# A change to a kernel

A Trainium2 kernel in Tile. Each change is traced through the code before it is run; then its result is given, and at the end why.

## The inputs

From the reference program:

~~~python
D_MODEL = 1024
BATCH = 1
SEQ = 1024
DEPTH = 1
HEAD_DIM = 64
N_HEADS_DIL = 8
N_HEADS_SB = 8
D_DIL = N_HEADS_DIL * HEAD_DIM
D_SB = N_HEADS_SB * HEAD_DIM
D_MIX = D_DIL + D_SB
DILATION_PATTERNS = ((128, 1), (512, 4), (2048, 16))
SB_BLOCK = 128
N_GROUPS = 4
EXPERTS_PER_GROUP = 8
N_EXPERTS = N_GROUPS * EXPERTS_PER_GROUP
TOP_K = 2
D_FF_EXPERT = D_MODEL // 2
MOE_BLOCK = 128
NORM_EPS = 1e-6
kernel_name = "hymba_dilated_stickbreak_hmoe_block"
_drawn_inputs = setup_inputs
def setup_inputs(seed: int = 0) -> dict:
    key = jax.random.key(seed)
    ks = jax.random.split(key, 16)
    d = D_MODEL
    def nrm(k, shape, std):
        return jax.random.normal(k, shape, jnp.float32) * std
    return {
        "x": nrm(ks[0], (BATCH, SEQ, d), 1.0),
        "c": nrm(ks[1], (BATCH, d), 1.0),
        "w_ada": nrm(ks[2], (DEPTH, d, 6 * d), 0.5 * d ** -0.5),
        "b_ada": nrm(ks[3], (DEPTH, 6 * d), 0.02),
        "g_mix": 1.0 + nrm(ks[4], (DEPTH, d), 0.02),
        "w_in": nrm(ks[5], (DEPTH, d, 3 * D_MIX), d ** -0.5),
        "g_dil_out": 1.0 + nrm(ks[6], (DEPTH, D_DIL), 0.02),
        "g_sb_out": 1.0 + nrm(ks[7], (DEPTH, D_SB), 0.02),
        "w_out": nrm(ks[8], (DEPTH, D_MIX, d), D_MIX ** -0.5),
        "g_ffn": 1.0 + nrm(ks[9], (DEPTH, d), 0.02),
        "w_group": nrm(ks[10], (DEPTH, d, N_GROUPS), d ** -0.5),
        "w_expert": nrm(ks[11], (DEPTH, d, N_EXPERTS), d ** -0.5),
        "w_gate": nrm(ks[12], (DEPTH, N_EXPERTS, d, D_FF_EXPERT), d ** -0.5),
        "w_up": nrm(ks[13], (DEPTH, N_EXPERTS, d, D_FF_EXPERT), d ** -0.5),
        "w_down": nrm(ks[14], (DEPTH, N_EXPERTS, D_FF_EXPERT, d), D_FF_EXPERT ** -0.5),
        "g_final": 1.0 + nrm(ks[15], (d,), 0.02),
    }
def setup_inputs(seed=0):
    import zlib
    import numpy as np
    out = dict(_drawn_inputs(seed))
    spreads = {}
    factors = {'g_mix': 6.093, 'g_dil_out': 8.0, 'g_sb_out': 8.0, 'g_ffn': 6.319, 'g_final': 2.863}
    for name, (base, spread) in spreads.items():
        noise = np.random.default_rng([zlib.crc32(name.encode()), seed]).standard_normal(out[name].shape)
        drawn = base * np.exp(spread * noise) if base else spread * noise
        out[name] = __import__('jax').numpy.asarray(drawn.astype(out[name].dtype))
    for name, factor in factors.items():
        out[name] = (out[name] * factor).astype(out[name].dtype)
    return out
~~~

## The kernel

This version passes the check below. Parts that the changes do not touch are left out, as marked.

~~~python
import numpy as np
import concourse.bass as bass
import concourse.bacc as bacc
import concourse.tile as tile
from concourse import mybir
from concourse.bass_utils import run_bass_kernel_spmd
F32 = mybir.dt.float32
F32R = mybir.dt.float32r
BF16 = mybir.dt.bfloat16
I32 = mybir.dt.int32
U32 = mybir.dt.uint32
AF = mybir.ActivationFunctionType
ALU = mybir.AluOpType
AX = mybir.AxisListType
PSUM = bass.MemoryType.PSUM
DRAM = bass.MemoryType.DRAM
T = 1024
D = 1024
KT = 8
NE = 32
CAP = 96
EPS = 1e-6
NSLOT = 49
ROW = 1028
BIG = 1.0e30
L7 = 3
LAG = 2
OSP = 24
LDS = [10, 11, 12, 13, 14, 15, 18, 24, 30, 36, 36]
PACE = 3
VADD = 2
XA, TA, DA = 6, 4, 5
LLX = 36
SLX = 4
LT = 24
PLO = ()
class Units:
    def __init__(self, items=()):
        self.items = [i if isinstance(i, tuple) else (i, 1, None) for i in items]
        self.total = sum(i[1] for i in self.items)
        self.spent = 0
    def upto(self, frac):
        while self.items and self.spent + self.items[0][1] / 2 <= frac * self.total:
            fn, cost, ready = self.items[0]
            if ready is not None and not ready():
                return
            self.items.pop(0)
            self.spent += cost
            fn()
    def take(self, n):
        for _ in range(n):
            fn, cost, _ = self.items.pop(0)
            self.spent += cost
            fn()
    def rest(self):
        self.take(len(self.items))
def build(nc, tc, I, out, cap=CAP):
    from contextlib import ExitStack
    ctx = ExitStack()
    pool = lambda name, bufs, **kw: ctx.enter_context(tc.tile_pool(name=name, bufs=bufs, **kw))
    cp = pool("const", 1)
    up = pool("u", NSLOT)
    sp = pool("small", 2)
    pS = pool("psS", 2, space=PSUM)
    pB = pool("psB", 4, space=PSUM)
    dp = pool("dram", 1, space=DRAM)
    V, A, G, PE = nc.vector, nc.scalar, nc.gpsimd, nc.tensor
    GATE = [0]
    def load(dst, src):
        d = nc.sync.dma_start(dst, src)
        if not GATE[0]:
            return
        queue_after(d, act_now())
    def act_now():
        return next(i for i in reversed(nc.cur_bb.bb.instructions) if i.engine == mybir.EngineType.Activation)
    def queue_after(d, ins):
        tc.add_manual_dep(d.ins, ins.name, mybir.DependencyInfo(
            mybir.DependencyClass.Sync, mybir.DependencyReason.DATA), reason="order of transfers")
    def slot(name, dt=F32):
        return up.tile([128, ROW], dt, name=name, tag="u")[:, :1024]
    def bank(name, shape=(128, 512)):
        return pB.tile(list(shape), F32, name=name, tag="b")
    def wide(name):
        return pS.tile([128, 1024], F32, name=name, tag="S")
    def f32(ap):
        return ap.bitcast(F32)
    ident = cp.tile([128, 128], F32, name="ident")
    identb = cp.tile([128, 128], BF16, name="identb")
    negb = cp.tile([128, 128], BF16, name="negb")
    trib = cp.tile([128, 128], BF16, name="trib")
    onesb = cp.tile([128, 128], BF16, name="onesb")
    ones = cp.tile([128, 128], F32, name="ones")
    iot = cp.tile([128, NE], F32, name="iot")
    tid = cp.tile([128, KT], I32, name="tid")
    cols = cp.tile([128, 80], F32, name="cols")
    wr = cp.tile([128, KT, 36], F32, name="wr")
    eps = cp.tile([128, 1], F32, name="eps")
    nc.sync.dma_start(cols, I["cols"])
    nc.sync.dma_start(ident, I["ident"])
    G.memset(eps, EPS)
    G.memset(ones, 1.0)
    G.memset(onesb, 1.0)
    modc = cp.tile([128, 48], F32, name="modc")
    amix = cp.tile([128, KT], F32, name="amix")
    affn = cp.tile([128, KT], F32, name="affn")
    b_ada = cols[:, 0:48]
    g_mix, g_ffn = cols[:, 48:56], cols[:, 56:64]
    g_out = cols[:, 64:72]
    def rsqrt(dst, ss, n, scale):
        t = sp.tile([128, 4, n], F32, name="rs", tag="rs%d" % n)
        v, h, u, q = (t[:, i] for i in range(4))
        V.tensor_scalar(v, ss, scale, EPS, op0=ALU.mult, op1=ALU.add)
        V.tensor_scalar(q.bitcast(I32), v.bitcast(I32), -0.5, 1597463007.0, op0=ALU.mult, op1=ALU.add)
        V.tensor_scalar(h, v, -0.5, None, op0=ALU.mult)
        for i in range(3):
            if n == 1:
                V.scalar_tensor_tensor(u, q, h, q, op0=ALU.mult, op1=ALU.mult)
            else:
                V.tensor_mul(u, q, q)
                V.tensor_mul(u, u, h)
            V.scalar_tensor_tensor(dst if i == 2 else q, u, 1.5, q, op0=ALU.add, op1=ALU.mult)
    mod3 = modc.rearrange("p (v k) -> p v k", v=6)
    bad3 = b_ada.rearrange("p (v k) -> p v k", v=6)
# ... lines 124 to 126 left out
    for k in range(KT):
        t = slot(f"xT{k}")
        nc.sync.dma_start(t, I["xT"][k * 128:(k + 1) * 128, :])
        xT.append(t)
    sc = slot("sc")
    A.activation(sc, cb, AF.Silu)
    def ada(v, k):
        w = slot(f"wada{v}_{k}")
        r = v * 1024 + k * 128
        load(w, I["w_adaT"][r:r + 128, :])
        return w
    def ada_red(w, v, k):
        V.tensor_tensor_reduce(w, w, sc, op0=ALU.mult, op1=ALU.add, scale=1.0, scalar=0.0,
                               accum_out=modc[:, v * 8 + k:v * 8 + k + 1])
    def load_wqk(i):
        raw = slot(f"wqk{i}")
        load(raw, I["wqk"][i])
        return raw
    def load_wv(m, s):
        raw = slot(f"wv{m}_{s}")
        load(raw, I["wv"][m, :, s * 1024:(s + 1) * 1024])
        return raw
    wa, wraw = {}, {}
    for k in range(KT):
        wa[k] = (ada(1, k), ada(0, k))
        if k == 0:
            wraw[0], wraw[1], wraw[2] = load_wqk(0), load_wqk(1), load_wv(0, 0)
        elif k == 2:
            wraw[3] = load_wv(0, 1)
    sq = [slot("xsq0")] + [slot(f"xsq{k}") for k in range(1, KT)]
# ... lines 157 to 163 left out
    def mod_k(k):
        ada_red(wa[k][0], 1, k)
        ada_red(wa[k][1], 0, k)
        V.tensor_add(mod3[:, 0:2, k], mod3[:, 0:2, k], bad3[:, 0:2, k])
        V.scalar_tensor_tensor(amix[:, k:k + 1], modc[:, 8 + k:9 + k], 1.0, g_mix[:, k:k + 1],
                               op0=ALU.add, op1=ALU.mult)
    mod_k(0)
    rx = cp.tile([128, KT], F32, name="rx")
    rsqrt(rx, ssx, KT, 1.0 / D)
    Rps = wide("Rps")
    dgs = slot("dgs")
    for k in range(KT):
        dg = dgs[:, k * 128:(k + 1) * 128]
        V.tensor_scalar_mul(dg, ident, rx[:, k:k + 1])
        PE.matmul(Rps[:, k * 128:(k + 1) * 128], ones, dg, start=True, stop=True)
    wsp = {}
    for i in range(4):
        hi, lo = slot(f"w0_{i}h", F32R), slot(f"w0_{i}l", F32R)
        if i == 3:
            Rb = slot("Rb")
            A.activation(Rb, Rps, AF.Copy)
        A.activation(hi, wraw[i], AF.Copy)
        (G if i > 1 else V).tensor_sub(lo, wraw[i], f32(hi))
        wsp[i] = [w.rearrange("p (k c) -> p k c", k=KT if i < 2 else 4) for w in (hi, lo)]
    hh, hl = [], []
    pw = [wide("pj0"), wide("pj1")]
    pb = [bank(f"pj{i}") for i in range(4)]
    acc = dp.tile([T, D], F32, name="acc")
    rows = dp.tile([4, 1024], F32, name="rows")
    def ada_units():
        us = []
        st = {}
        def fetch(v, k):
            st[v, k] = ada(v, k)
        def red(v, k):
            ada_red(st[v, k], v, k)
        order = [(v, k) for v in (2, 4, 3, 5) for k in range(KT)]
        for i, (v, k) in enumerate(order):
            us.append(lambda v=v, k=k: (fetch(v, k), red(v, k)))
        def fin():
            V.tensor_add(modc[:, 16:48], modc[:, 16:48], b_ada[:, 16:48])
            V.scalar_tensor_tensor(affn, modc[:, 32:40], 1.0, g_ffn, op0=ALU.add, op1=ALU.mult)
            for i, src in enumerate((modc[:, 16:24], affn, modc[:, 24:32], modc[:, 40:48])):
                nc.sync.dma_start(rows[i].rearrange("(k p) -> p k", p=128), src)
        us.append(fin)
        return us
    def split(raw, name, hi=A, lo=V):
        h = slot(name + "h", F32R)
        l = slot(name + "l", F32R)
        (A.copy if hi is A else hi.tensor_copy)(h, raw)
        lo.tensor_sub(l, raw, f32(h))
        return h, l
    QK, evacs = {}, []
    def flush():
        for fn in evacs:
            fn()
        evacs.clear()
    def qk_alloc(p, which):
        if which == 0:
            QK[p] = dict(sa=slot(f"sa{p}", F32R), sb=slot(f"sb{p}", F32R))
        else:
            QK[p].update(ka=slot(f"ka{p}", F32R), kb=slot(f"kb{p}", F32R), kl=slot(f"kl{p}", F32R))
    def qk_evac(p, which, c, ps):
        t = QK[p]
        if which == 0:
            A.activation(t["sa"][0:64, c], ps[0:64], AF.Copy)
            A.activation(t["sb"][64:128, c], ps[64:128], AF.Copy)
            V.tensor_sub(t["sa"][64:128, c], ps[0:64], f32(t["sa"][0:64, c]))
            V.tensor_sub(t["sb"][0:64, c], ps[64:128], f32(t["sb"][64:128, c]))
        else:
            A.activation(t["ka"][0:64, c], ps[0:64], AF.Copy)
            A.activation(t["kb"][64:128, c], ps[64:128], AF.Copy)
            A.activation(t["ka"][64:128, c], ps[0:64], AF.Copy)
            A.activation(t["kb"][0:64, c], ps[64:128], AF.Copy)
            V.tensor_sub(t["kl"][0:64, c], ps[0:64], f32(t["ka"][0:64, c]))
            V.tensor_sub(t["kl"][64:128, c], ps[64:128], f32(t["kb"][64:128, c]))
    def qk_units(p):
        st = {}
        def fetch(which):
            st["raw", which] = load_wqk(2 * p + which)
        def prep(which):
            hi, lo = split(st.pop(("raw", which)), f"w{which}{p}")
            st[which] = (hi.rearrange("p (k c) -> p k c", k=KT), lo.rearrange("p (k c) -> p k c", k=KT))
        def mm(which, half, k0):
            if k0 == 0:
                if half == 0:
                    qk_alloc(p, which)
                st["ps"] = bank(f"pj{p}_{which}_{half}")
            ps = st["ps"]
            hi, lo = st[which]
            c = slice(half * 512, half * 512 + 512)
            for k in (k0, k0 + 1):
                PE.matmul(ps, hi[:, k, :], hh[k][:, c], start=(k == 0), stop=False)
                PE.matmul(ps, hi[:, k, :], hl[k][:, c], start=False, stop=False)
                PE.matmul(ps, lo[:, k, :], hh[k][:, c], start=False, stop=(k == KT - 1))
            if k0 == 6:
                evacs.append(lambda: qk_evac(p, which, c, ps))
        out = []
        for which in (0, 1):
            ms = [(lambda w=which, h=h, k=k0: mm(w, h, k)) for h in (0, 1) for k0 in (0, 2, 4, 6)]
            out.append((lambda w=which: fetch(w), lambda w=which: prep(w), ms))
        return out
    VV = {}
    def v_units(m):
        st = {}
        def fetch():
            for s in (0, 1):
                st["raw", s] = load_wv(m, s)
        def prep():
            for s in (0, 1):
                hi, lo = split(st.pop(("raw", s)), f"wv{m}_{s}", hi=V)
                st["h", s] = hi.rearrange("p (k c) -> p k c", k=4)
                st["l", s] = lo.rearrange("p (k c) -> p k c", k=4)
        def mm(tt, k0):
            if k0 == 0:
                if tt == 0:
                    VV[m] = [slot(f"v{m}_{s}").rearrange("p (t c) -> p t c", t=4) for s in (0, 1)]
                st["ps"] = bank(f"pv{m}_{tt}", (128, 256))
            ps = st["ps"]
            c = slice(tt * 128, tt * 128 + 128)
            for k in range(k0, k0 + 4):
                wh, wl = st["h", k // 4][:, k % 4], st["l", k // 4][:, k % 4]
                PE.matmul(ps, hh[k][:, c], wh, start=(k == 0), stop=False)
                PE.matmul(ps, hh[k][:, c], wl, start=False, stop=False)
                PE.matmul(ps, hl[k][:, c], wh, start=False, stop=(k == KT - 1))
            if k0 == 4:
                A.activation(VV[m][tt // 4][:, tt % 4], ps, AF.Copy)
        return [(fetch, prep, [(lambda t=tt, k=k0: mm(t, k)) for tt in range(KT) for k0 in (0, 4)])]
    oT_dram = dp.tile([4, 128, 4, 256], F32, name="oT_dram")
    osum = {}
    OT, OG, r_out, Bt = {}, {}, {}, {}
    ready = set()
    S, P, PT = {}, {}, {}
    def info(s):
        p, i = divmod(s, 16)
        if p == KT - 1:
            return p, 2 * (3 - i // 4) + i % 4 // 2, i % 2, False
        return p, i // 2, i % 2, p < 4
    def load_bias(p):
        for hd in (0, 1):
            Bt[p, hd] = slot(f"B{p}_{hd}")
            load(Bt[p, hd], I["bias"][2 * p + hd])
    def qk(s_):
        p, qb, hd, dil = info(s_)
        t = QK[p]
        L = T - 128 * qb
        s = wide(f"S{s_}")
        S[s_] = s
        q = slice(qb * 128, qb * 128 + 128)
        sq, kk = (t["sa"], t["ka"]) if hd == 0 else (t["sb"], t["kb"])
        r = slice(0, 64) if hd == 0 else slice(64, 128)
        for c0 in range(0, L, 512):
            n = min(512, L - c0)
            kc = slice(qb * 128 + c0, qb * 128 + c0 + n)
            o = s[:, c0:c0 + n]
            last = dil or c0 > 0
            PE.matmul(o, sq[:, q], kk[:, kc], start=True, stop=False)
            PE.matmul(o, sq[r, q], t["kl"][r, kc], start=False, stop=last)
            if not last:
                PE.matmul(s[:, 0:128], identb, negb, start=False, stop=True)
    def soft_a(s_):
        p, qb, hd, dil = info(s_)
        L = T - 128 * qb
        s = S.pop(s_)[:, :L]
        e = slot(f"P{s_}")
        P[s_] = [e]
        if dil:
            e = e[:, :L]
            st = sp.tile([128, 4], F32, name=f"st{s_}", tag="st", bufs=4)
            V.tensor_tensor_reduce(e, s, Bt[p, hd][:, :L], op0=ALU.add, op1=ALU.min, scale=-0.125,
                                   scalar=BIG, accum_out=st[:, 0:1])
            A.activation(e, e, AF.Exp, bias=st[:, 0:1], scale=-1.0, accum_out=st[:, 2:3])
            P[s_].append(st)
        else:
            k = slot(f"K{s_}")
            A.activation(k[:, :L], s, AF.Sigmoid, scale=-0.125)
            A.activation(e[:, :L], s, AF.Sigmoid, scale=0.125)
            P[s_].append(k)
    def soft_b(s_):
        p, qb, hd, dil = info(s_)
        L = T - 128 * qb
        b, k = P[s_]
        if dil:
            V.reciprocal(k[:, 3:4], k[:, 2:3])
            V.tensor_scalar_mul(b[:, :L], b[:, :L], k[:, 3:4])
        else:
            V.tensor_tensor_scan(k[:, :L], k[:, :L], k[:, :L], 1.0, op0=ALU.mult, op1=ALU.bypass)
            V.tensor_mul(b[:, 1:L], b[:, 1:L], k[:, 0:L - 1])
    def trans(s_):
        p, qb, hd, dil = info(s_)
        g, qo = qb // 2, qb % 2
        nj = KT - 2 * g
        if qo == 0:
            PT[p, g, hd] = [slot(f"PT{s_}_{x}").rearrange("p (j q) -> p j q", j=4)
                            for x in range((nj + 3) // 4)]
        e = P.pop(s_)[0]
        for x in range((nj + 3) // 4):
            j0, j1 = max(4 * x, qo), min(4 * x + 4, nj)
            if j1 <= j0:
                continue
            tp = bank(f"tp{s_}_{x}").rearrange("p (j q) -> p j q", j=4)
            for jl in range(j0, j1):
                PE.transpose(tp[:, jl - 4 * x, :], e[:, (jl - qo) * 128:(jl - qo) * 128 + 128], ident)
            dst = PT[p, g, hd][x][:, j0 - 4 * x:j1 - 4 * x, qo * 128:qo * 128 + 128]
            if dil or (s_ + x) % 4 == 0:
                A.activation(dst, tp[:, j0 - 4 * x:j1 - 4 * x, :], AF.Copy)
            else:
                V.tensor_copy(dst, tp[:, j0 - 4 * x:j1 - 4 * x, :])
    def pv(p, g):
        nj = KT - 2 * g
        ps = bank(f"o{p}_{g}", (128, 256))
        if p >= 4:
            if p == 4:
                OG[g] = slot(f"og{g}").rearrange("p (i q) -> p i q", i=4)
            dst = OG[g][:, p - 4]
        else:
            if g == 0:
                OT[p] = slot(f"oT{p}").rearrange("p (g q) -> p g q", g=4)
            dst = OT[p][:, g]
        order = list(range(1, nj)) + [0]
        pt = [PT.pop((p, g, hd)) for hd in (0, 1)]
        for n, jl in enumerate(order):
            j = 2 * g + jl
            w = 256 if jl else 128
            for hd in (0, 1):
                c = (p % 2) * 128 + hd * 64
                PE.matmul(ps[hd * 64:hd * 64 + 64, 0:w], VV[p // 2][j // 4][:, j % 4, c:c + 64],
                          pt[hd][jl // 4][:, jl % 4, 0:w],
                          start=(n == 0), stop=(n == nj - 1))
        A.activation(dst, ps, AF.Copy)
        squares(p, g, dst)
        if p == 7:
            split_o(1, g, OG.pop(g), slice(3, 4))()
        elif p < 4 and g == 3:
            nc.sync.dma_start(oT_dram.rearrange("g r i q -> r i g q")[:, p], OT.pop(p))
    def squares(p, g, src):
        grp = p // 4
        if p % 4 == 0 and grp not in osum:
            osum[grp] = slot(f"osum{grp}").rearrange("p (g q) -> p g q", g=4)
        if p % 4 == 0:
            G.tensor_mul(osum[grp][:, g], src, src)
        else:
            sq = sp.tile([128, 256], F32, name=f"osq{p}_{g}", tag="osq", bufs=1)
            G.tensor_mul(sq, src, src)
            G.tensor_add(osum[grp][:, g], osum[grp][:, g], sq)
    for grp in (0, 1):
        r_out[grp] = cp.tile([128, KT], F32, name=f"r_out{grp}")
    def norm_tiles(grp, t0, t1):
        ss = bank(f"sso{grp}_{t0}", (128, KT))
        for tt in range(t0, t1):
            PE.matmul(ss[:, tt:tt + 1], osum[grp][:, tt // 2, tt % 2 * 128:tt % 2 * 128 + 128], ones[:, 0:1],
                      start=True, stop=True)
        rsqrt(r_out[grp][:, t0:t1], ss[:, t0:t1], t1 - t0, 1.0 / 512)
    bc = {}
    WO, OS, X1 = {}, {}, {}
    def load_bc(i, name):
        bc[name] = slot("bc_" + name)
        load(bc[name], rows[i:i + 1, :].broadcast_to([128, 1024]))
    def load_wo(k):
        WO[k] = slot(f"wo{k}")
        load(WO[k], I["w_out"][k * 128:(k + 1) * 128, :])
    def gate_wo(k, eng):
        eng.tensor_mul(WO[k], WO[k], bc["gate"])
    def split_wo(k):
        raw = WO[k]
        hi, lo = WO[k] = (slot(f"wo{k}h", F32R), slot(f"wo{k}l", F32R))
        A.activation(hi, raw, AF.Copy, scale=g_out[:, k:k + 1])
        return lambda: V.scalar_tensor_tensor(lo, raw, g_out[:, k:k + 1], f32(hi), op0=ALU.mult, op1=ALU.subtract)
    OS = {}
    def load_o(g):
        OT["d", g] = slot(f"oTr{g}").rearrange("p (i q) -> p i q", i=4)
        load(OT["d", g], oT_dram[g])
    def split_o(grp, g, raw, part=slice(0, 4)):
        if (grp, g) not in OS:
            OS[grp, g] = tuple(slot(f"o{grp}{g}{n}", F32R).rearrange("p (i q) -> p i q", i=4) for n in "hl")
        hi, lo = OS[grp, g]
        A.activation(hi[:, part], raw[:, part], AF.Copy)
        return lambda: V.tensor_sub(lo[:, part], raw[:, part], f32(hi[:, part]))
    def load_x1(tt, src):
        X1[tt] = slot(f"x1_{tt}")
        load(X1[tt], src[tt * 128:tt * 128 + 128, :])
    def out_mm(grp, tt, h):
        g, c = tt // 2, slice(tt % 2 * 128, tt % 2 * 128 + 128)
        n = slice(h * 512, h * 512 + 512)
        o = bank(f"op{grp}_{tt}_{h}")
        oh, ol = OS[grp, g]
        for i in range(4):
# ... lines 451 to 453 left out
            PE.matmul(o, ol[:, i, c], wh[:, n], start=False, stop=(i == 3))
        if grp == 1 and tt % 2 == 0 and h == 0:
            norm_tiles(1, tt, tt + 2)
        V.scalar_tensor_tensor(X1[tt][:, n], o, r_out[grp][:, tt:tt + 1], X1[tt][:, n],
                               op0=ALU.mult, op1=ALU.add)
    def x1_store(tt):
        nc.sync.dma_start(acc[tt * 128:tt * 128 + 128, :], X1.pop(tt))
    TL = [6, 7, 4, 5, 2, 3, 0, 1]
    def out_units():
        us = []
        put = lambda f, cost=0: us.append((f, cost, None))
        low = {}
        def start():
            GATE[0] = 1
            load_bc(0, "gate")
            for k in range(4):
                load_wo(k)
            load_o(3)
            load_o(2)
            for tt in TL[:2]:
                load_x1(tt, I["x"])
        def wsplit(k):
            low["w", k] = split_wo(k)
        def osplit(g):
            low["o", g] = split_o(0, g, OT.pop(("d", g)))
        put(start)
        put(lambda: None, 2)
        put(lambda: gate_wo(0, V))
        put(lambda: gate_wo(1, G))
        put(lambda: osplit(3))
        put(lambda: (wsplit(0), gate_wo(2, V)), 1)
        put(lambda: (low.pop(("o", 3))(), low.pop(("w", 0))(), wsplit(1), gate_wo(3, G)), 1)
        put(lambda: (low.pop(("w", 1))(), wsplit(2)), 1)
        put(lambda: (low.pop(("w", 2))(), wsplit(3)), 1)
        put(lambda: low.pop(("w", 3))())
        for n, tt in enumerate(TL):
            k, g = 4 + n // 2, tt // 2
            put(lambda t=tt: out_mm(0, t, 0), 2)
            if n + 2 < KT:
                put(lambda t=TL[n + 2]: load_x1(t, I["x"]))
            if n % 2 == 0:
                put(lambda k=k: load_wo(k))
                if g > 0:
                    put(lambda g=g: osplit(g - 1))
            else:
                put(lambda k=k: gate_wo(k, G))
                if g > 1:
                    put(lambda g=g: load_o(g - 2))
            put(lambda t=tt: out_mm(0, t, 1), 2)
            if n % 2 == 0:
                if g > 0:
                    put(lambda g=g: low.pop(("o", g - 1))())
                if k > 4:
                    put(lambda k=k: low.pop(("w", k - 1))())
            else:
                put(lambda k=k: wsplit(k))
            put(lambda t=tt: x1_store(t))
        put(lambda: low.pop(("w", 7))())
        return us
    h2d = dp.tile([T, ROW], F32, name="h2d")
    lst = dp.tile([cap * NE, 1], I32, name="lst")
    ini = cp.tile([cap, NE], I32, name="ini")
    G.memset(ini, 4095)
    nc.sync.dma_start(lst.rearrange("(s e) c -> s (e c)", e=NE), ini)
    csum = cp.tile([128, NE], BF16, name="csum")
    G.memset(csum, 0.0)
    wov = cp.tile([128, NE, KT], F32, name="wov")
    lg8s = [cp.tile([128, 8], F32, name=f"lg8_{i}") for i in (0, 1)]
    for t8 in lg8s:
        G.memset(t8, -BIG)
    R = {}
    scat = []
    def small(tt, shape, name, dt=F32):
        return sp.tile([128] + list(shape), dt, name=f"{name}{tt}", tag=name)
    def route0(tt):
        h2 = H2.pop(tt)
        h2T = slot(f"h2T_{tt}")
        for x in (0, 1):
            tp = bank(f"h2p{tt}_{x}")
            for i in range(4):
                k = 4 * x + i
                PE.transpose(tp[:, i * 128:(i + 1) * 128], h2[:, k * 128:(k + 1) * 128], ident)
            A.activation(h2T[:, x * 512:(x + 1) * 512], tp, AF.Copy)
        R[tt] = h2T
    def logits(tt):
        h2T = R[tt]
        lt = bank(f"lt{tt}", (36, 128))
        for k in range(KT):
            PE.matmul(lt, wr[:, k, :], h2T[:, k * 128:(k + 1) * 128], start=(k == 0), stop=(k == KT - 1))
        lts = h2T[:36, 0:128]
        A.activation(lts, lt, AF.Copy)
        R[tt] = lts
    def route1(tt):
# ... lines 547 to 557 left out
        V.tensor_tensor(lge.rearrange("p (g e) -> p g e", g=4), lp[:, 4:36].rearrange("p (g e) -> p g e", g=4),
                        pen.unsqueeze(2).broadcast_to([128, 4, 8]), op=ALU.add)
        me, ie, ief = z([8], "me"), z([8], "ie", U32), z([2], "ief")
        V.max(out=me, in_=lge)
# ... lines 562 to 564 left out
        V.tensor_scalar(o1, iot, ief[:, 0:1], None, op0=ALU.is_equal)
        V.scalar_tensor_tensor(cc, iot, ief[:, 1:2], o1, op0=ALU.is_equal, op1=ALU.add)
        V.tensor_scalar(o2, iot, ief[:, 1:2], None, op0=ALU.is_equal)
        nm, eg, sg, e2 = z([2], "nm"), z([4], "eg"), z([1], "sg"), z([1], "e2")
# ... lines 569 to 573 left out
    def route2(tt):
# ... lines 575 to 580 left out
        rk, j1 = z([2], "rk"), z([NE], "j1")
        V.tensor_tensor_reduce(j1, o1, rp, op0=ALU.mult, op1=ALU.add, scale=1.0, scalar=0.0,
                               accum_out=rk[:, 0:1])
        V.tensor_tensor_reduce(j1, o2, rp, op0=ALU.mult, op1=ALU.add, scale=1.0, scalar=0.0,
                               accum_out=rk[:, 1:2])
        ov, ds_, di = z([2], "ov"), z([2], "ds"), z([2], "di", I32)
        V.tensor_scalar(ov, rk, float(cap), 1.0e6, op0=ALU.is_ge, op1=ALU.mult)
        V.scalar_tensor_tensor(ds_, rk, float(NE), ief, op0=ALU.mult, op1=ALU.add)
        V.tensor_add(di, ds_, ov)
        V.tensor_add(csum, csum, cc)
        for c in (0, 1):
# ... lines 592 to 594 left out
            for p in scat:
                tc.declare_no_dep(g.ins, p, reason="each place is taken once")
            scat.append(g.ins)
        r["rk"] = rk
    def route3(tt):
# ... lines 600 to 619 left out
    def norm2(tt):
        c = slice(tt * 128, tt * 128 + 128)
        x1 = X1.pop(tt)
        nc.sync.dma_start(acc[c, :], x1)
        h2 = slot(f"h2_{tt}")
        ss2 = sp.tile([128, 2], F32, name=f"ss2_{tt}", tag="ss2")
        r2 = sp.tile([128, 1], F32, name=f"r2_{tt}", tag="r2")
        for h in (0, 1):
            n = slice(h * 512, h * 512 + 512)
            A.activation(h2[:, n], x1[:, n], AF.Square, accum_out=ss2[:, h:h + 1])
        H2[tt] = (x1, h2, ss2, r2)
    def norm2b(tt, late):
        c = slice(tt * 128, tt * 128 + 128)
        x1, h2, ss2, r2 = H2[tt]
        V.tensor_add(ss2[:, 0:1], ss2[:, 0:1], ss2[:, 1:2])
        rsqrt(r2, ss2[:, 0:1], 1, 1.0 / D)
        for h in (0, 1):
            n = slice(h * 512, h * 512 + 512)
            V.scalar_tensor_tensor(h2[:, n], x1[:, n], r2, bc["a"][:, n], op0=ALU.mult, op1=ALU.mult)
            (V if late or h < VADD else G).tensor_add(h2[:, n], h2[:, n], bc["sh"][:, n])
        nc.sync.dma_start(h2d[c, 0:1024], h2)
        H2[tt] = h2
    EW, ES, XE, ST = {}, {}, {}, {}
    fetched = []
    order = [("G", 0, k) for k in range(KT)]
    order.insert(XA, ("X", 1, 0))
    for e in range(NE):
        nxt = [("G", e + 1, k) for k in range(KT)] if e + 1 < NE else []
        if e + 2 < NE:
            nxt.insert(XA, ("X", e + 2, 0))
        order += nxt[:TA] + [("T", e, 0)] + nxt[TA:DA] + [("D", e, f) for f in range(4)] + [("Y", e, 0)] + nxt[DA:]
    wseq = [o for o in order if o[0] in "GD"]
    wpos = {o: n for n, o in enumerate(wseq)}
    loaded, splitted, after = [0], [0], [None]
    def load_to(n):
        while loaded[0] < min(n, len(wseq)):
            kind, e, i = wseq[loaded[0]]
            c = i if kind == "G" else KT + i
            w = slot(f"ew{e}_{c}")
            d = nc.sync.dma_start(w, I["we"][e, :, c * 1024:(c + 1) * 1024])
            if after[0] is None:
                queue_after(d, act_now())
                if len(fetched) >= PACE:
                    queue_after(d, fetched[-PACE])
                fetched.append(d.ins)
            else:
                queue_after(d, after[0])
            EW[kind, e, i] = w
            loaded[0] += 1
    def split_to(n):
        while splitted[0] < min(n, len(wseq)):
            o = wseq[splitted[0]]
            ES[o] = split(EW.pop(o), "es%s%d_%d" % o, lo=G if splitted[0] % 12 in PLO else V)
            splitted[0] += 1
    PRE = [0]
    def end_units():
        p0 = lambda f: (f, 0, None)
        us = [p0(lambda: (load_bc(1, "a"), load_bc(2, "sh"), load_x1(TL[0], acc), load_x1(TL[1], acc)))]
        for n in range(KT + 3):
            rdy = (lambda g=TL[n] // 2: g in ready) if n < KT else None
            if n < KT:
                us.append((lambda t=TL[n]: out_mm(1, t, 0), 2, rdy))
                if n + 2 < KT:
                    us.append(p0(lambda t=TL[n + 2]: load_x1(t, acc)))
            if 1 <= n <= KT:
                us.append(p0(lambda t=TL[n - 1], n=n: norm2b(t, n >= KT - 1)))
            if 2 <= n < KT + 2:
                us.append((lambda t=TL[n - 2]: logits(t), 1, None))
            if n < KT:
                us.append((lambda t=TL[n]: (out_mm(1, t, 1), norm2(t)), 2, None))
            if 2 <= n < KT + 2:
                us.append(p0(lambda t=TL[n - 2]: route1(t)))
            if 1 <= n <= KT:
                us.append((lambda t=TL[n - 1]: route0(t), 0.5, None))
            if n >= 3:
                us.append(p0(lambda t=TL[n - 3]: route2(t)))
                us.append(p0(lambda t=TL[n - 3]: route3(t)))
            us.append(p0(lambda n=n: load_to(LOADS[n])))
        return us
    LOADS = LDS
    jobs = {0: qk_units(1), 1: qk_units(2) + v_units(1), 2: qk_units(3), 3: qk_units(4) + v_units(2),
            4: qk_units(5), 5: qk_units(6) + v_units(3), 6: qk_units(7), 7: []}
    flat = [(p, j) for p in range(KT) for j in jobs[p]]
    work = {p: [] for p in range(KT)}
    seq = []
    for n, (p, (fetch, prep, ms)) in enumerate(flat):
        seq.append((p, fetch, prep, ms))
    for n, (p, fetch, prep, ms) in enumerate(seq):
        items = list(ms)
        h = len(items) // 2
        if n + 1 < len(seq):
            items.insert(h, seq[n + 1][2])
        if n + 2 < len(seq):
            items.insert(1, seq[n + 2][1])
        work[p] += items
    for k in range(KT):
        a = slot(f"hh{k}", F32R)
        b = slot(f"hl{k}", F32R)
        (V if k == 0 else G).tensor_mul(xT[k], xT[k], Rb)
        V.tensor_scalar(xT[k], xT[k], amix[:, k:k + 1], modc[:, k:k + 1], op0=ALU.mult, op1=ALU.add)
        A.activation(a, xT[k], AF.Copy)
        if k + 1 < KT:
            mod_k(k + 1)
        V.tensor_sub(b, xT[k], f32(a))
        if k == 4:
            seq[0][1]()
            seq[1][1]()
            load_bias(0)
        if k == 6:
            seq[0][2]()
        hh.append(a)
        hl.append(b)
        for i in (0, 1):
            hi, lo = wsp[i]
            for half in (0, 1):
                c = slice(half * 512, half * 512 + 512)
                ps = pw[i][:, c]
                PE.matmul(ps, hi[:, k, :], a[:, c], start=(k == 0), stop=False)
                PE.matmul(ps, lo[:, k, :], a[:, c], start=False, stop=False)
                PE.matmul(ps, hi[:, k, :], b[:, c], start=False, stop=(k == KT - 1))
        wh, wl = (w[:, k % 4] for w in wsp[2 + k // 4])
        for tt in range(KT):
            c = slice(tt * 128, tt * 128 + 128)
            ps = pb[tt // 2][:, (tt % 2) * 256:(tt % 2) * 256 + 256]
            PE.matmul(ps, a[:, c], wh, start=(k == 0 and tt % 2 == 0), stop=False)
            PE.matmul(ps, a[:, c], wl, start=False, stop=False)
            PE.matmul(ps, b[:, c], wh, start=False, stop=(k == KT - 1 and tt % 2 == 1))
    au = ada_units()
    for i, u in enumerate(au):
        work[i // 11].insert(3 * (i % 11) + 2, u)
    ou = out_units()
    OSPLIT = OSP
    work[6] += ou[:OSPLIT]
    work[7] = ou[OSPLIT:] + end_units()
    nc.sync.dma_start(wr, I["wr"])
    cst = slot("cst")
    nc.sync.dma_start(cst[:, 0:256], I["masks"])
    V.tensor_copy(negb, cst[:, 0:128])
    V.tensor_copy(trib, cst[:, 128:256])
    V.tensor_copy(identb, ident)
    G.iota(iot, pattern=[[1, NE]], base=0, channel_multiplier=0, allow_small_or_imprecise_dtypes=True)
    G.iota(tid, pattern=[[128, KT]], base=0, channel_multiplier=1)
    VV[0] = [slot(f"v0_{s_}").rearrange("p (t c) -> p t c", t=4) for s_ in (0, 1)]
    for i in range(4):
        (V.tensor_copy if i % 2 else A.copy)(VV[0][i // 2][:, 2 * (i % 2):2 * (i % 2) + 2],
                                             pb[i].rearrange("p (t c) -> p t c", t=2))
    for which in (0, 1):
        qk_alloc(0, which)
        for half in (0, 1):
            c = slice(half * 512, half * 512 + 512)
            qk_evac(0, which, c, pw[which][:, c])
    units = Units(work[0])
    units.take(5)
    NS = 128
    pend, last, fresh, late = list(range(NS)), [], set(), []
    for s_ in range(NS + L7 + 1):
        if s_ < NS:
            p, i = divmod(s_, 16)
            wgt = [0.35 + (T - 128 * info(16 * p + j)[1]) / 1024 for j in range(16)]
            tot = sum(wgt)
            if i == 0 and p:
                units.rest()
                flush()
                units = Units(work[p])
            if i == 0 and p < 3:
                load_bias(p + 1)
            qk(s_)
            soft_a(s_)
        if 1 <= s_ <= NS:
            soft_b(s_ - 1)
        flush()
        if s_ < NS:
            units.upto((sum(wgt[:i]) + 0.5 * wgt[i]) / tot)
        ready.update(fresh)
        fresh.clear()
        todo = [t for t in pend if t <= s_ - (L7 if t >= 112 else LAG)]
        for fn in late:
            fn()
        late.clear()
        for t in todo:
            trans(t)
            pend.remove(t)
            pp, qb, hd, dil = info(t)
            if pp == 7 and qb % 2 == 1 and hd == 0:
                late.append(split_o(1, qb // 2, OG[qb // 2], slice(0, 3)))
        if s_ < NS:
            units.upto(sum(wgt[:i + 1]) / tot)
        else:
            units.upto(1.0)
        for t in last:
            pp, qb, hd, dil = info(t)
            if qb % 2 == 1 and hd == 1:
                pv(pp, qb // 2)
                if pp == 7:
                    fresh.add(qb // 2)
        last = todo
        if s_ == 64 + 8:
            norm_tiles(0, 0, KT)
    ready.update(fresh)
    units.rest()
    load_bc(3, "gate2")
    ls = cp.tile([cap, NE], I32, name="ls")
    G.dma_start(ls, lst.rearrange("(s e) c -> s (e c)", e=NE))
    def load_x(e):
        xe = up.tile([128, ROW], F32, name=f"xe{e}", tag="u")
        G.memset(xe[:cap], 0.0)
        g = G.indirect_dma_start(out=xe[:cap], out_offset=None, in_=h2d[:],
                                 in_offset=bass.IndirectOffsetOnAxis(ap=ls[:, e:e + 1], axis=0),
                                 bounds_check=T - 1, oob_is_err=False)
        XE[e] = xe
        if e == 1:
            after[0] = g.ins
    def xpose(e):
        xe = XE.pop(e)
        xh, xl = slot(f"xh{e}", F32R), slot(f"xl{e}", F32R)
        xh = xh[:, :KT * cap].rearrange("p (k t) -> p k t", k=KT)
        xl = xl[:, :KT * cap].rearrange("p (k t) -> p k t", k=KT)
        for s in (0, 1):
            tp = bank(f"xp{e}_{s}", (128, 4, cap))
            for i in range(4):
                k = 4 * s + i
                PE.transpose(tp[:, i, :], xe[:cap, k * 128:(k + 1) * 128], ident[:cap, :cap])
            A.activation(xh[:, 4 * s:4 * s + 4], tp, AF.Copy)
            V.tensor_sub(xl[:, 4 * s:4 * s + 4], tp, f32(xh[:, 4 * s:4 * s + 4]))
        wt = sp.tile([cap, 1], F32, name=f"wt{e}", tag="wt", bufs=3)
        G.tensor_scalar(wt, xe[:cap, 1026:1027], float(e), xe[:cap, 1025:1026], op0=ALU.is_equal, op1=ALU.mult)
        G.tensor_add(wt, wt, xe[:cap, 1024:1025])
        ST[e] = dict(xh=xh, xl=xl, wt=wt)
    def mm3(ps, ah, al, o, i, n):
        hi, lo = ES.pop(o)
        for a, w, first, last in ((ah, hi, i == 0, False), (ah, lo, False, False), (al, hi, False, i == n - 1)):
            for c in (0, 512):
                PE.matmul(ps[:cap, c:c + 512], a[:, i, :], w[:, c:c + 512], start=first, stop=last)
    def gate_up(e, k):
        st = ST[e]
        if k == 0:
            st["gu"] = wide(f"gu{e}")
        mm3(st["gu"], st["xh"], st["xl"], ("G", e, k), k, KT)
        if k == KT - 1:
            ps = st.pop("gu")
            act = slot(f"act{e}")
            A.activation(act[:cap, 0:512], ps[:cap, 0:512], AF.Silu)
            V.tensor_mul(act[:cap, 0:512], act[:cap, 0:512], ps[:cap, 512:1024])
            st["act"] = act
    def act_t(e):
        st = ST[e]
        act = st.pop("act")
        at = slot(f"at{e}", F32R)
        st["ah"] = at[:, 0:4 * cap].rearrange("p (k t) -> p k t", k=4)
        st["al"] = at[:, 512:512 + 4 * cap].rearrange("p (k t) -> p k t", k=4)
        tp = bank(f"ap{e}", (128, 4, cap))
        for f in range(4):
            PE.transpose(tp[:, f, :], act[:cap, f * 128:(f + 1) * 128], ident[:cap, :cap])
        A.activation(st["ah"], tp, AF.Copy)
        V.tensor_sub(st["al"], tp, f32(st["ah"]))
    def down(e, f):
        st = ST[e]
        if f == 0:
            st["y"] = wide(f"y{e}")
        mm3(st["y"], st["ah"], st["al"], ("D", e, f), f, 4)
    def finish(e):
        st = ST.pop(e)
        ps = st["y"]
        ys = slot(f"ys{e}")
        if e < NE - 1:
            A.activation(ys[:cap], ps[:cap], AF.Copy, scale=st["wt"])
            (G if e < NE - 2 else V).tensor_mul(ys[:cap], ys[:cap], bc["gate2"][:cap])
            add_rows(e, ys)
        else:
            V.scalar_tensor_tensor(ys[:cap], ps[:cap], st["wt"], bc["gate2"][:cap], op0=ALU.mult, op1=ALU.mult)
            V.tensor_add(XL[:cap], XL[:cap], ys[:cap])
            f_square(-1, XL, cap)
            ST["last"] = ys
    def add_rows(e, ys):
        G.indirect_dma_start(out=acc[:], out_offset=bass.IndirectOffsetOnAxis(ap=ls[:, e:e + 1], axis=0),
                             in_=ys[:cap], in_offset=None, bounds_check=T - 1, oob_is_err=False,
                             compute_op=ALU.add)
    ssf = cp.tile([128, KT + 1], F32, name="ssf")
    rf = cp.tile([128, KT + 1], F32, name="rf")
    FX, FY = [], {}
    def f_load():
        for tt in range(KT):
            x = slot(f"fx{tt}")
            nc.sync.dma_start(x, acc[tt * 128:tt * 128 + 128, :])
            FX.append(x)
        G.memset(XL[:cap], 0.0)
        G.indirect_dma_start(out=XL[:cap], out_offset=None, in_=acc[:],
                             in_offset=bass.IndirectOffsetOnAxis(ap=ls[:, NE - 1:NE], axis=0),
                             bounds_check=T - 1, oob_is_err=False)
        G.memset(ssf, 1.0)
    def f_square(tt, x, n=128):
        FY[tt] = slot(f"fy{tt}")
        A.activation(FY[tt][:n], x[:n], AF.Square, accum_out=ssf[:n, tt + 1:tt + 2])
    def f_out(tt):
        x, y = FX[tt], FY.pop(tt)
        if tt not in (1, 3, 5):
            V.scalar_tensor_tensor(y, x, rf[:, tt + 1:tt + 2], gf, op0=ALU.mult, op1=ALU.mult)
        else:
            A.activation(y, x, AF.Copy, scale=rf[:, tt + 1:tt + 2])
            G.tensor_mul(y, y, gf)
        nc.sync.dma_start(out[tt * 128:tt * 128 + 128, :], y)
    LL, SL = LLX, SLX
# ... lines 922 to 926 left out
    for o in order:
        kind, e, i = o
        if kind in "GD":
            load_to(max(loaded[0], wpos[o] + LL - wpos[o] * LT // len(wseq)))
            split_to(wpos[o] + SL)
        if kind == "G":
            gate_up(e, i)
        elif kind == "X":
            xpose(e)
            if e + 2 < NE:
                load_x(e + 2)
        elif kind == "T":
            act_t(e)
        elif kind == "D":
            down(e, i)
        else:
            finish(e)
            if e == NE - 2:
                XL, gf = slot("xlast"), slot("gf")
                nc.sync.dma_start(gf, I["g_final"].broadcast_to([128, 1024]))
                f_load()
        if e == NE - 1 and kind == "D" and i == 3:
            for tt in range(4):
                f_square(tt, FX[tt])
# ... lines 951 to 966 left out
    cmax = cp.tile([128, 1], F32, name="cmax")
    cmi = cp.tile([128, 1], I32, name="cmi")
    V.reduce_max(cmax, cnt, axis=AX.X)
    V.tensor_copy(cmi, cmax)
    wovd = dp.tile([128, NE, KT], F32, name="wovd")
    rv = nc.values_load(cmi[0:1, 0:1], min_val=0, max_val=T)
    with tc.If(rv > cap):
        add_rows(NE - 1, ST.pop("last"))
        nc.sync.dma_start(wovd, wov)
        with tc.For_i(0, NE, 1) as e:
# ... lines 977 to 979 left out
            wc = sp.tile([128, KT], F32, name="wc")
            nc.sync.dma_start(wc, wovd[:, bass.ds(e, 1), :].rearrange("p o t -> p (o t)"))
            work2 = [[slot(f"o{n}{i}") for n in ("x", "xt", "act", "ys", "ac")] for i in (0, 1)]
            for tt in range(KT):
                c = slice(tt * 128, tt * 128 + 128)
                x, xt, act, y, a = work2[tt % 2]
                nc.sync.dma_start(x, h2d[c, 0:1024])
# ... lines 987 to 1015 left out
        for tt in range(KT):
            x = slot(f"ofx{tt}")
            nc.sync.dma_start(x, acc[tt * 128:tt * 128 + 128, :])
            fx.append(x)
        for tt in range(KT):
            x = fx[tt]
            y = slot(f"ofy{tt}")
            ss = sp.tile([128, 2], F32, name=f"ssf_{tt}", tag="ssf")
# ... lines 1024 to 1044 left out
def layout(x, c, w_ada, b_ada, g_mix, w_in, g_dil_out, g_sb_out, w_out, g_ffn,
# ... lines 1046 to 1070 left out
    arrays = dict(x=xr, xT=cc(xr.T), c=cc(c.reshape(1, 1024)), w_adaT=cc(w_ada[0].T), cols=cols,
                  wqk=cc(wqk), wv=cc(wv), w_out=cc(w_out[0]), wr=cc(wr), we=cc(we),
                  g_final=cc(g_final.reshape(1, 1024)))
    arrays.update(constants())
    return arrays
def kernel(**inputs):
    arrays = layout(**inputs)
    nc = bacc.Bacc("TRN2", target_bir_lowering=False, num_devices=1)
    I = {k: nc.dram_tensor(k, v.shape, mybir.dt.from_np(v.dtype), kind="ExternalInput").ap()
         for k, v in arrays.items()}
    out = nc.dram_tensor("out", (T, D), F32, kind="ExternalOutput").ap()
    with tile.TileContext(nc) as tc:
        with tc.manual_schedule():
            build(nc, tc, I, out)
    r = run_bass_kernel_spmd(nc, [arrays], core_ids=[0])
    o = np.asarray(r.results[0]["out"])
    return np.ascontiguousarray(o[::-1]).reshape(1, T, D)
~~~

## The check

Each version is built for the chip and then run in the instruction-level simulator with its race detector on. The run must end, and the outputs must be finite and agree with the reference within bounds. A version can fail by a data race, a semaphore race, a deadlock, NaN or inf, wrong values, a read of memory that it has not written, or a refusal by the build. The simulator fills memory that was never written with NaN and refuses most reads of bytes that still belong to an earlier tile. Tile gives a tile its slot at its first write; tiles of one tag take their slots in the order in which the code first writes them, while other ready work may be reordered; a deadlock over slots is found when the kernel is built.

## Change 1, to the kernel above

~~~diff
--- before.py
+++ after.py
@@ -24,6 +24,11 @@
 ROW = 1028
 BIG = 1.0e30
 L7 = 3
+WG = 0.35
+DEF =  1
+ORD = ["qabupt", "qabutup", "qabutp"]
+ADAS = [(0, 11, 2, 3), (1, 11, 2, 3), (2, 11, 2, 3)]
+BI = 10
 LAG = 2
 OSP = 24
 LDS = [10, 11, 12, 13, 14, 15, 18, 24, 30, 36, 36]
@@ -258,6 +263,8 @@
                 PE.matmul(ps, lo[:, k, :], hh[k][:, c], start=False, stop=(k == KT - 1))
             if k0 == 6:
                 evacs.append(lambda: qk_evac(p, which, c, ps))
+                if not DEF:
+                    flush()
         out = []
         for which in (0, 1):
             ms = [(lambda w=which, h=h, k=k0: mm(w, h, k)) for h in (0, 1) for k0 in (0, 2, 4, 6)]
@@ -745,8 +752,12 @@
             PE.matmul(ps, a[:, c], wl, start=False, stop=False)
             PE.matmul(ps, b[:, c], wh, start=False, stop=(k == KT - 1 and tt % 2 == 1))
     au = ada_units()
-    for i, u in enumerate(au):
-        work[i // 11].insert(3 * (i % 11) + 2, u)
+    i = 0
+    for p, n, at, step in ADAS:
+        for j in range(n):
+            work[p].insert(at + step * j, au[i + j])
+        i += n
+    assert i == len(au)
     ou = out_units()
     OSPLIT = OSP
     work[6] += ou[:OSPLIT]
@@ -775,43 +786,48 @@
     for s_ in range(NS + L7 + 1):
         if s_ < NS:
             p, i = divmod(s_, 16)
-            wgt = [0.35 + (T - 128 * info(16 * p + j)[1]) / 1024 for j in range(16)]
+            wgt = [WG + (T - 128 * info(16 * p + j)[1]) / 1024 for j in range(16)]
             tot = sum(wgt)
             if i == 0 and p:
                 units.rest()
                 flush()
                 units = Units(work[p])
-            if i == 0 and p < 3:
+            if i == BI and p < 3:
                 load_bias(p + 1)
-            qk(s_)
-            soft_a(s_)
-        if 1 <= s_ <= NS:
-            soft_b(s_ - 1)
-        flush()
-        if s_ < NS:
-            units.upto((sum(wgt[:i]) + 0.5 * wgt[i]) / tot)
-        ready.update(fresh)
-        fresh.clear()
+        steps = ORD[0 if p < 4 else 1 if p < 7 else 2]
+        n = 0
         todo = [t for t in pend if t <= s_ - (L7 if t >= 112 else LAG)]
-        for fn in late:
-            fn()
-        late.clear()
-        for t in todo:
-            trans(t)
-            pend.remove(t)
-            pp, qb, hd, dil = info(t)
-            if pp == 7 and qb % 2 == 1 and hd == 0:
-                late.append(split_o(1, qb // 2, OG[qb // 2], slice(0, 3)))
-        if s_ < NS:
-            units.upto(sum(wgt[:i + 1]) / tot)
-        else:
-            units.upto(1.0)
-        for t in last:
-            pp, qb, hd, dil = info(t)
-            if qb % 2 == 1 and hd == 1:
-                pv(pp, qb // 2)
-                if pp == 7:
-                    fresh.add(qb // 2)
+        for c in steps:
+            if c == "q" and s_ < NS:
+                qk(s_)
+            elif c == "a" and s_ < NS:
+                soft_a(s_)
+            elif c == "b" and 1 <= s_ <= NS:
+                soft_b(s_ - 1)
+            elif c == "f":
+                flush()
+            elif c == "u":
+                n += 1
+                units.upto((sum(wgt[:i]) + n / steps.count("u") * wgt[i]) / tot if s_ < NS else 1.0)
+            elif c == "t":
+                ready.update(fresh)
+                fresh.clear()
+                for fn in late:
+                    fn()
+                late.clear()
+                for t in todo:
+                    trans(t)
+                    pend.remove(t)
+                    pp, qb, hd, dil = info(t)
+                    if pp == 7 and qb % 2 == 1 and hd == 0:
+                        late.append(split_o(1, qb // 2, OG[qb // 2], slice(0, 3)))
+            elif c == "p":
+                for t in last:
+                    pp, qb, hd, dil = info(t)
+                    if qb % 2 == 1 and hd == 1:
+                        pv(pp, qb // 2)
+                        if pp == 7:
+                            fresh.add(qb // 2)
         last = todo
         if s_ == 64 + 8:
             norm_tiles(0, 0, KT)
~~~

### Trace

1. The hunks, in order.
- Constants: `WG = 0.35`, `DEF = 1`, `ORD`, `ADAS`, `BI = 10`.
- `mm` in `qk_units`: `if not DEF: flush()`; touches `evacs` and the `pj` banks (pool `pB`, tag "b", `bufs=4`).
- Ada insertion: `ADAS` replaces `i // 11`, `3 * (i % 11) + 2`; touches `work[0..2]`.
- `wgt` uses `WG`.
- `load_bias(p + 1)` moves from `i == 0` to `i == 10`; touches `Bt`, tag "u".
- The loop body becomes a string of steps from `ORD`; touches `flush`, `units.upto`, `trans`, `pv`, `ready`, `late`, tags "b", "u", "S".

2. Constants. `WG` equals the old 0.35. `DEF = 1` makes `not DEF` false, so the new `flush()` never runs.

3. Ada insertion. `au` holds 32 units plus `fin`, 33 in all; `ADAS` gives 11+11+11 = 33 and the assert holds. Unit `i + j` goes to `work[p]` at `2 + 3j`, the old position. The lists are identical.

4. Bias. Is `Bt[p+1]` written before it is read? `load_bias(1)` runs at `s_ = 10`, first read in `soft_a(16)`; `Bt[2]` at 26, read at 32; `Bt[3]` at 42, read at 48. Each write precedes its read, and the slots are held for less time.

5. Removed lines. No string in `ORD` contains "f": "qabupt", "qabutup", "qabutp". The old per-step `flush()` is therefore gone. The only flush left is
`if i == 0 and p: units.rest(); flush()`.
Each `mm` with `k0 == 6` appends `qk_evac(p, which, c, ps)`, the only reader of its bank `pj{p}_{which}_{half}`. A tile is released after its last accessor, so each such bank now stays held until the next phase begins. Does tag "b" have enough slots?

6. Contents of `work[0]`. `seq` begins (0, q of pair 1, 8 mms), (0, k of pair 1, 8 mms), (1, q of pair 2), (1, k of pair 2). Writing m for `which = 0` and n for `which = 1`:
- first entry: m0, fetch2, m1, m2, m3, prep1, m4..m7
- second entry: n0, fetch3, n1, n2, n3, prep2, n4..n7

After the 11 ada inserts (A0..A10), 31 items:
0 m0, 1 fetch2, 2 A0, 3 m1, 4 m2, 5 A1, 6 m3, 7 prep1, 8 A2, 9 m4, 10 m5, 11 A3, 12 m6, 13 m7, 14 A4, 15 n0, 16 fetch3, 17 A5, 18 n1, 19 n2, 20 A6, 21 n3, 22 prep2, 23 A7, 24 n4, 25 n5, 26 A8, 27 n6, 28 n7, 29 A9, 30 A10.
New banks open at items 0 (`pj1_0_0`), 9 (`pj1_0_1`), 15 (`pj1_1_0`), 24 (`pj1_1_1`). That is four banks in phase 0, none read before `s_ = 16`.

7. Pace in phase 0. `wgt[j] = 0.35 + (1 - qb/8)` with `qb = j // 2`: 1.35, 1.35, 1.225, 1.225, 1.1, 1.1, 0.975, 0.975, 0.85, 0.85, 0.725, 0.725, 0.6, 0.6, 0.475, 0.475; `tot = 14.6`. "qabupt" has one "u", so the fraction is `sum(wgt[:i+1]) / tot`. `take(5)` has spent 5 and `total = 31`. Item j runs when `j + 0.5 <= frac * 31`.
- `s_ = 3`: 5.15/14.6·31 = 10.9, items up to 10; `pj1_0_1` opens.
- `s_ = 5`: 7.35 gives 15.6; item 15 runs, `pj1_1_0` opens.
- `s_ = 9`: 11.0 gives 23.4; items up to 22.
- `s_ = 10`: 11.725 gives 24.9; item 24 runs, `pj1_1_1` opens.

8. Slots of tag "b". The four `pb` tiles were evacuated to `VV[0]` before the loop and are free. From `s_ = 5` three slots are held by `pj1_*`; one slot remains. `trans` and `pv` each read their bank at once (`A.activation(dst, tp...)`, `A.activation(dst, ps, AF.Copy)`), so they can pass one after another through that slot up to `s_ = 9`. At `s_ = 10`, step "u", `pj1_1_1` takes the fourth slot. Step "p" has `last = [7]` (`qb = 3`, `hd = 1`), so `pv(0, 1)` calls `bank("o0_1", (128, 256))`. All four slots are held. Same-tag tiles are first written in code order, so `o0_1`, then `tp8_0` in `trans(8)`, need the release of some `pj1_*` tile, which comes only from `qk_evac` at `s_ = 16`.

9. Can the evacuations run ahead of their place? The Trainium skill, "PSUM — Partial Sum Buffer", states that the ScalarE and VectorE queues are strict FIFO; the build runs under `tc.manual_schedule()`. In code order the `qk_evac` activations stand behind the ScalarE copy out of `o0_1`, which waits for a bank: a cycle. The case where ready work is reordered needs its own test. `qk_evac(1, 0, ...)` makes the first write of `sa1` and `sb1`, tag "u", and that write is now traced at `s_ = 16`. Tag "u" tiles first written earlier in code include `oT0` (written at `s_ = 6`, fine), `PT8_0` and the later `PT10`, `PT12`, `PT13` tiles, written at `s_ = 10` to 15 by copies out of `tp` banks. `sa1` must take its slot after `PT8_0`; `PT8_0` needs `tp8_0`; `tp8_0` needs a "b" slot; the slot needs the evacuation that writes `sa1` (or `ka1`, later still). The cycle stands on every schedule.

10. Trace-time lookups. `flush()` at `s_ = 16` precedes `qk(16)`, so `sa1`, `sb1`, `ka1`, `kb1`, `kl1` have writers in code before their readers, and `QK[1]` was filled by `qk_alloc` at items 0 and 15. In "qabupt", `pv` uses `last`, the previous step's `todo`, whose `trans` ran one step earlier, so `PT.pop((p, g, hd))` finds both heads. For `s_ >= 128`, `p` stays 7 and `ORD[2]` applies; `pend` empties at `s_ = 130`, the last `pv` runs at 131 and `ready.update(fresh)` follows the loop. With one "u" in phase 7 the `load_to` pacing against 49 "u" slots shifts; part of `out_mm` and the routes is left out, and the total is not formed here.

11. Later phases. Phase 1 holds four `pj2_*` banks and also needs `pv1_*` banks from `v_units(1)`; phases 2 to 6 each open four `pj` banks as well. The same shortage recurs, but phase 0 meets it first.

12. Weighing. Steps 2 to 4 and 10 close without a fault; no operand or engine changed. Dropping the per-step `flush()` leaves four `pj1_*` tiles holding all four "b" slots at `s_ = 10`, with their release depending on work that needs a fifth slot. This is certain on every schedule and is a slot deadlock found when the kernel is built, before any run. The forecast is a deadlock.

Verdict before the run: it deadlocks (chance of passing: 4 in 100).

### Result

The version deadlocked.

~~~text
DeadlockException: Deadlock detected!
Tile o0_1_1030 (needed by I-1031, InstMatmult from kernel.py::397) is waiting for a slot of tag 'b' of pool 'psB' (bufs=4); all of that tag's slots are held by pj1_0_0_679, pj1_0_1_775, pj1_1_0_856, pj1_1_1_1023.
If the tiles on a line above must be live at the same time, raise bufs= for their tag or give some of them another tag.
  line 1098, in kernel: with tile.TileContext(nc) as tc:
~~~

## Trying a fix

Steps 5 to 8 found this fault. The message's `pj1_0_0`, `pj1_0_1`, `pj1_1_0` and `pj1_1_1` are all four slots of tag 'b', and `o0_1` is the tile of `pv(0, 1)`. A repair must restore the per-step "f" wherever `qk_units` are dealt out; phase 7 has none.

~~~diff
--- before.py
+++ after.py
@@ -27,5 +27,5 @@
 WG = 0.35
 DEF =  1
-ORD = ["qabupt", "qabutup", "qabutp"]
+ORD = ["qabfupt", "qabfutup", "qabutp"]
 ADAS = [(0, 11, 2, 3), (1, 11, 2, 3), (2, 11, 2, 3)]
 BI = 10
~~~

Each finished `pj` bank is evacuated in the next step, so phases 0 to 3 hold at most one finished and one open bank, which leaves room for `o` and `tp` tiles. Phases 4 to 6 regain the passing order exactly. Phase 7 leaves `evacs` empty after the flush at `s_ = 112`. The remaining risk is its single "u", which shifts `out_mm` and `load_to` among the 49 slots of tag 'u'; readiness comes later, so a pass is likely. Chance of passing: 86 in 100.

The patched version passed the check.

The run confirms that the build finds an order for the slots and that the outputs agree with the reference; it was not run on a chip. The patch cures the fault and gives up holding evacuations until the next phase; phases 4 to 6 return to the earlier order. No run tested either changed string alone. "must restore" is too strong: with `DEF = 0`, `mm` would flush after each `k0 == 6` and release the same banks.

## Why change 1 failed

The rule comes from the code and the message: a tile keeps its slot until its last accessor, and a `pj` bank has one reader, `qk_evac`, queued by `evacs.append(...)`. Before the change, the `flush()` after `soft_b` ran on every step, so a finished bank was released before the `trans` and `pv` of the following step asked for theirs.

On a chip. The build stops while the instructions are being ordered, so no program exists and nothing reaches a chip.

The trace in hindsight. Step 5 found the cause and steps 7 and 8 decided it; their pace figures recount correctly.

Step 9 is false in "the later `PT10`, `PT12`, `PT13` tiles": `trans(10)` has `qb = 5`, `qo = 1` and allocates none. The tiles are `PT8_0`, `PT9_0`, `PT12_0`, `PT13_0`, first written at `s_` = 10, 11, 14, 15.

The result agrees with step 9's conclusion: the evacuations did not run ahead. The recurrence in step 11 was never reached by the failing version. Step 10 formed no total of the "u" slots; the patched version keeps the single "u" of phase 7 and passes, so the shifted `load_to` pacing fits the 49 slots.

To carry over. When a change reorders a software-pipelined loop or makes a deferred PSUM evacuation optional, find where each deferred reader is now traced. Count the tiles of that tag live until then against `bufs`, including the banks that the steps in between request.
